# A change to a kernel

A Trainium2 kernel in Tile. Each change is traced through the code before it is run; then its result is given, and at the end why.

## The inputs

From the reference program:

~~~python
D_MODEL = 1024
BATCH = 1
SEQ = 512
DEPTH = 2
GRID_W = 64
CTX_LEN = 256
HEAD_DIM = 64
GROUP_W = D_MODEL // 4
N_HEADS = GROUP_W // HEAD_DIM
N_KV_HEADS = N_HEADS // 2
GQ = N_HEADS // N_KV_HEADS
KV_W = N_KV_HEADS * HEAD_DIM
IN_W = 5 * GROUP_W + 2 * (GROUP_W + 2 * KV_W)
SHORT_CONV = 3
CONF_CONV = 31
WINDOW = 128
Q_BLOCK = 128
N_EXPERTS = 16
EXPERT_FF = D_MODEL
CAPACITY_FACTOR = 2
ROPE_THETA = 10000.0
EPS = 1e-6
DEPTH_2 = 1
ROPE_THETA_2 = 500000.0
D_FF = 2816
MLA_HEADS = 8
MLA_Q_RANK = 256
MLA_KV_RANK = 128
MLA_NOPE = 64
MLA_ROPE = 32
MLA_V = 64
MLA_WIDTH = MLA_HEADS * MLA_V
DIFF_HEADS = 4
DIFF_HEAD_DIM = 64
DIFF_ROT = DIFF_HEAD_DIM // 4
DIFF_WIDTH = DIFF_HEADS * 2 * DIFF_HEAD_DIM
IN_SPLITS = (MLA_Q_RANK, MLA_KV_RANK, MLA_ROPE, DIFF_WIDTH, DIFF_WIDTH, DIFF_WIDTH, D_MODEL, D_MODEL)
IN_COLS = sum(IN_SPLITS)
_first_inputs = second_inputs
_narrow_inputs = second_inputs
_drawn_inputs = setup_inputs
def setup_inputs(seed=0):
    out = dict(first_inputs(seed))
    for name, value in second_inputs(seed + 1).items():
        if name != "x":
            out[name + "_2"] = value
    return out
def setup_inputs(seed=0):
    import zlib
    import numpy as np
    out = dict(_drawn_inputs(seed))
    spreads = {}
    factors = {'sink': 8.0,
     'q_norm_g': 8.0,
     'k_norm_g': 8.0,
     'diff_lam_q2_2': 7.208,
     'diff_lam_k2_2': 7.208}
    for name, (base, spread) in spreads.items():
        noise = np.random.default_rng([zlib.crc32(name.encode()), seed]).standard_normal(out[name].shape)
        drawn = base * np.exp(spread * noise) if base else spread * noise
        out[name] = __import__('jax').numpy.asarray(drawn.astype(out[name].dtype))
    for name, factor in factors.items():
        out[name] = (out[name] * factor).astype(out[name].dtype)
    return out
~~~

## The kernel

This version passes the check below. Parts that the changes do not touch are left out, as marked.

~~~python
from contextlib import ExitStack
import concourse.bass as bass
import concourse.tile as tile
from concourse import mybir
F32 = mybir.dt.float32
F32R = mybir.dt.float32r
BF = mybir.dt.bfloat16
I32 = mybir.dt.int32
U32 = mybir.dt.uint32
AF = mybir.ActivationFunctionType
ALU = mybir.AluOpType
AX = mybir.AxisListType
PSUM = bass.MemoryType.PSUM
DRAM = bass.MemoryType.DRAM
D = 1024
S = 512
C = 256
NX = 4
NC = 2
EPS = 1e-6
NW = 6
NW2 = 7
NEG = -1.0e30
TWO_PI = 6.283185307179586
LAM_INIT = 0.8 - 0.6
PI_PARTS = (6.28125, 0.0019350051879882812, 3.0199159819e-07)
PV = {}
# ... lines 28 to 35 left out
NPV = _n
CT = {}
# ... lines 38 to 44 left out
NCT = _n
RV = {}
# ... lines 47 to 50 left out
NRV = _n
def MARK(_):
    pass
class Kern:
    def __init__(self, tc, ctx, a):
        self.tc, self.nc, self.a = tc, tc.nc, a
        nc = self.nc
        self.const = ctx.enter_context(tc.tile_pool(name="const", bufs=1))
        self.xy = ctx.enter_context(tc.tile_pool(name="xy", bufs=2))
        self.wp = ctx.enter_context(tc.tile_pool(name="wp", bufs=NW))
        self.smp = ctx.enter_context(tc.tile_pool(name="smp", bufs=3))
        self.wx = None
        self.psa = ctx.enter_context(tc.tile_pool(name="psa", bufs=2, space=PSUM))
        self.psd = ctx.enter_context(tc.tile_pool(name="psd", bufs=2, space=PSUM))
        self.psb = ctx.enter_context(tc.tile_pool(name="psb", bufs=2, space=PSUM))
        self.dram = ctx.enter_context(tc.tile_pool(name="dram", bufs=1, space=DRAM))
# ... lines 67 to 72 left out
        self.cap = 2
        self.evn = 0
        self.load_consts()
    def nm(self, s):
        self.n += 1
        return f"{s}{self.n}"
    def phase(self, **pools):
        es = ExitStack()
        for name, bufs in pools.items():
            setattr(self, name, es.enter_context(self.tc.tile_pool(name=self.nm(name), bufs=bufs)))
        return es
    def w8(self, shape, dt=F32, s="w", pool=None):
        return (pool or self.wp).tile([128] + list(shape), dt, name=self.nm(s), tag="w")
    def one(self, pool, shape, dt=F32, s="o", bufs=None):
        return pool.tile([128] + list(shape), dt, name=self.nm(s), tag=s, bufs=bufs)
    def t2(self, shape=(512,), dt=F32, s="t"):
        return self.t2p.tile([128] + list(shape), dt, name=self.nm(s), tag="t2")
    def p3(self, shape=(768,), dt=F32, s="p"):
        return self.p3p.tile([128] + list(shape), dt, name=self.nm(s), tag="p3")
    def sm(self, w, tag, dt=F32, bufs=None):
        return self.smp.tile([128, w], dt, name=self.nm(tag), tag=tag, bufs=bufs)
    def pa(self, shape=(512,)):
        return self.psa.tile([128] + list(shape), F32, name=self.nm("pa"), tag="pa")
    def pd(self, shape=(512,)):
        return self.psd.tile([128] + list(shape), F32, name=self.nm("pd"), tag="pd")
    def pb(self, shape=(1024,)):
        return self.psb.tile([128] + list(shape), F32, name=self.nm("pb"), tag="pb")
    def load_consts(self):
        nc, a, const = self.nc, self.a, self.const
        self.pv = const.tile([128, NPV], F32, name="pv")
        nc.scalar.dma_start(out=self.pv, in_=a["pv"])
        self.ct = const.tile([128, NCT], F32, name="ct")
        nc.scalar.dma_start(out=self.ct, in_=a["cst"])
        self.rv = const.tile([128, NRV], F32, name="rv")
        nc.gpsimd.dma_start(out=self.rv, in_=a["rowv"].to_broadcast([128, NRV]))
        self.ident = self.ctv("ident")
        self.identb = const.tile([128, 128], BF, name="identb")
        nc.vector.tensor_copy(self.identb, self.ident)
        self.mgt = const.tile([128, 128], BF, name="mgtb")
        nc.vector.tensor_copy(self.mgt, self.ctv("mgt"))
        self.mlt = const.tile([128, 128], BF, name="mltb")
        nc.vector.tensor_copy(self.mlt, self.ctv("mlt"))
        self.junk = const.tile([128, 1024], BF, name="junk")
    def pvv(self, name, i0=0, n=None):
        o, w = PV[name]
        n = w - i0 if n is None else n
        return self.pv[:, o + i0:o + i0 + n]
    def ctv(self, name):
        o, w = CT[name]
        return self.ct[:, o:o + w]
    def rvv(self, name, i0=0, n=None):
        o, w = RV[name]
        n = w - i0 if n is None else n
        return self.rv[:, o + i0:o + i0 + n]
    def issue(self):
        shape, ap, kind = self.entries[self.nissued]
        pool = self.wp
        if kind == "x" and self.wx is not None and (self.nissued - self.w0) % (NW + NW2) >= NW:
            pool = self.wx
        t = self.w8(shape, pool=pool)
        self.nc.sync.dma_start(out=t, in_=ap)
        self.ring.append(t)
        self.nissued += 1
    def pump(self):
        while self.nissued < len(self.entries) and self.nissued - self.nfree < self.cap:
            if self.cap > NW and self.entries[self.nissued][2] != "x":
                break
            self.issue()
    def take(self):
        if not self.ring:
            self.issue()
        self.ntaken += 1
        return self.ring.pop(0)
    def rel(self, n):
        self.nfree += n
        self.pump()
    def take_hl(self, pool=None):
        nc = self.nc
        w = self.take()
        shape = list(w.shape[1:])
        hi = self.w8(shape, F32R, "wh", pool)
        lo = self.w8(shape, F32R, "wl", pool)
        n = shape[0] // 2
        for i, s in enumerate((slice(0, n), slice(n, None)) if n else (slice(None),)):
            nc.scalar.copy(hi[:, s], w[:, s])
            (nc.gpsimd if i else nc.vector).tensor_tensor(lo[:, s], w[:, s], hi[:, s].bitcast(F32), op=ALU.subtract)
        self.rel(1)
        return hi, lo
    def rsqrt(self, v, w):
        nc = self.nc
        y = self.sm(w, f"rsy{w}")
        t = self.sm(w, f"rst{w}")
        nc.vector.tensor_scalar(t.bitcast(I32), v.bitcast(I32), 1, None, op0=ALU.logical_shift_right)
        nc.vector.tensor_scalar(y.bitcast(I32), t.bitcast(I32), -1.0, float(0x5F3759DF),
                                op0=ALU.mult, op1=ALU.add)
        for _ in range(3):
            nc.vector.scalar_tensor_tensor(t, y, -0.5, v, op0=ALU.mult, op1=ALU.mult)
            nc.vector.tensor_tensor(t, t, y, op=ALU.mult)
            nc.vector.scalar_tensor_tensor(y, t, 1.5, y, op0=ALU.add, op1=ALU.mult)
        return y
    def rms_scale(self, src, nt):
        nc = self.nc
        ss = self.sm(nt, f"ss{nt}")
        for t in range(nt):
            nc.scalar.activation(out=self.junk, in_=src(t), func=AF.Square, accum_out=ss[:, t:t + 1])
        v = self.sm(nt, f"v{nt}")
        nc.vector.tensor_scalar(v, ss, 1.0 / D, EPS, op0=ALU.mult, op1=ALU.add)
        return self.rsqrt(v, nt)
    def split(self, src, hi, lo, eng=None):
        nc = self.nc
        nc.scalar.copy(hi, src)
        (eng or nc.gpsimd).tensor_tensor(lo, src, hi.bitcast(F32), op=ALU.subtract)
    def evac(self, out, in_):
        self.evn += 1
        if self.evn % 2:
            self.nc.scalar.copy(out, in_)
        else:
            self.nc.vector.tensor_copy(out, in_)
    def mm3(self, ps, l, r, first, last):
        nc = self.nc
        nc.tensor.matmul(ps, lhsT=l[0], rhs=r[0], start=first, stop=False)
        nc.tensor.matmul(ps, lhsT=l[0], rhs=r[1], start=False, stop=False)
        nc.tensor.matmul(ps, lhsT=l[1], rhs=r[0], start=False, stop=last)
    def norm_T(self, xs, nt, acol, bcol, hi, lo):
        nc = self.nc
        n = nt * 128
# ... lines 199 to 208 left out
    def mods_steps(self, rounds):
        nc = self.nc
        for l, r in rounds:
# ... lines 212 to 233 left out
            yield
    def mod(self, l, m, i):
        return self.mods[l][:, m, i * 8:(i + 1) * 8]
    def affine(self, l, m, which):
        a = self.const.tile([128, 8], F32, name=self.nm("aff"))
        self.nc.vector.scalar_tensor_tensor(a, self.mod(l, m, 3 * which + 1), 1.0,
                                            self.pvv("n2" if which else "n1", l * 8, 8),
                                            op0=ALU.add, op1=ALU.mult)
        return a
    def row_bcast(self, vec, out, halves=None):
        nc = self.nc
        for h in range(2):
            ps = self.pa()
            for j in range(4):
                k = 4 * h + j
                nc.tensor.matmul(ps[:, j * 128:(j + 1) * 128], lhsT=vec[:, k:k + 1].to_broadcast([128, 128]),
                                 rhs=self.ident, start=True, stop=True)
            self.evac(out[:, h * 512:(h + 1) * 512], ps)
    def dense_entries(self, name, l, n0, n1, shape):
        for i in range(n0, n1):
            src = self.a[name][l, i] if l is not None else self.a[name][i]
            if len(shape) == 2:
                src = src.rearrange("p (a b) -> p a b", a=shape[0])
            self.entries.append((list(shape), src, "d"))
    def ada_entry(self, l, r, k):
        self.entries.append(([2048], self.a["ada_w"][l * D + k * 128:l * D + (k + 1) * 128, r * 2048:(r + 1) * 2048], "a"))
    def expert_entries(self, l):
        for e in range(16):
            for nm in ("w_gate", "w_up", "w_down"):
                for q in range(4):
                    r0 = (l * 16 + e) * D + q * 256
                    self.entries.append(([2, 1024], self.a[nm][r0:r0 + 256, :].rearrange("(k p) f -> p k f", p=128), "x"))
# ... lines 266 to 283 left out
        def ffn(i):
            for f0, nf in ((0, 6), (6, 5)):
                for p in range(f0, f0 + nf):
                    self.dense_entries(f"f{i}g", None, p, p + 1, (8, 256))
                    self.dense_entries(f"f{i}u", None, p, p + 1, (8, 256))
                for h in range(2):
                    for q in range(3):
                        n = 4 if f0 == 0 or q < 2 else 2
                        r = (2 * f0 + 4 * q) * 128
                        self.entries.append(([n, 512], self.a[f"f{i}d"][r:r + n * 128, h * 512:(h + 1) * 512]
                                             .rearrange("(k p) f -> p k f", p=128), "d"))
# ... lines 295 to 305 left out
    def load_x(self, src, srcc):
        nc = self.nc
        if src is not None:
            self.x = [self.xy.tile([128, 2, 1024], F32, name=self.nm("x"), tag="xy") for _ in range(2)]
            for t in range(4):
                nc.scalar.dma_start(out=self.xt(t), in_=src[t * 128:(t + 1) * 128, :])
        if srcc is not None:
            self.xc = self.xy.tile([128, 2, 1024], F32, name=self.nm("xc"), tag="xyc", bufs=1)
            for t in range(2):
                nc.scalar.dma_start(out=self.ct_(t), in_=srcc[t * 128:(t + 1) * 128, :])
    def xt(self, t):
        return self.x[t // 2][:, t % 2]
    def ct_(self, t):
        return self.xc[:, t]
    def first_block(self):
        nc, a = self.nc, self.a
        self.load_x(a["x"], a["ctx"])
        self.sT = self.const.tile([128, 8, 32], F32, name="sT")
        nc.gpsimd.memset(self.sT, 0.0)
        nc.scalar.activation(out=self.sT[:, :, 0:2], in_=self.pvv("c").rearrange("p (k m) -> p k m", m=2), func=AF.Silu)
        self.mods = [self.const.tile([128, 2, 48], F32, name=f"mods{l}") for l in range(2)]
        self.pump()
        self.rope_angles()
        es = self.phase(t2p=4)
        for _ in self.mods_steps([(0, 0)]):
            pass
        es.close()
        for l in range(2):
            self.layer(l)
    def layer(self, l):
        nc = self.nc
        last = l == 1
        T = [(0, NX, self.xt), (1, NC, self.ct_)]
        es = self.phase(t2p=7, p3p=3, cu=1)
        ea = self.phase(att=1)
        eh = self.phase(hp=1)
        MARK("norm")
        hT = []
        for m, nt, src in T:
            A = self.affine(l, m, 0)
            B = self.mod(l, m, 0)
            r = self.rms_scale(src, nt)
            for t in range(nt):
                nc.vector.tensor_scalar(src(t), src(t), r[:, t:t + 1], None, op0=ALU.mult)
            n = nt * 128
            hi = self.one(self.hp, (8, n), F32R, f"hh{m}")
            lo = self.one(self.hp, (8, n), F32R, f"hl{m}")
            sel = lambda t: (lambda k: t[:, k])
            self.norm_T(src, nt, lambda k: A[:, k:k + 1], lambda k: B[:, k:k + 1], sel(hi), sel(lo))
            hT.append((sel(hi), sel(lo)))
        yT = [self.xy.tile([128, 4, 512], F32, name=self.nm("y"), tag="xy") for _ in range(2)]
        y = [lambda k: yT[k // 4][:, k % 4]]
        if not last:
            ycT = self.xy.tile([128, 8, 256], F32, name=self.nm("yc"), tag="xyc", bufs=1)
            y.append(lambda k: ycT[:, k])
        kq = self.qkv_group(l, hT, last)
        ep = self.phase(ptp=2)
        self.attn_window(l, kq, y[0])
        self.attn_global(l, kq, y[0])
        if not last:
            self.attn_ctx(l, kq, y[1])
        self.conv_group(l, hT, y, last)
        ep.close()
        eh.close()
        ea.close()
        T = T[:1] if last else T
        eo = self.phase(yo=1, wo=4)
        self.out_proj(l, y, T)
        eo.close()
        es.close()
        self.moe(l, T)
    def conv_group(self, l, hT, y, last):
        MARK("conv_group")
        nc = self.nc
        sets = [(0, 512)] if last else [(0, 512), (1, 256)]
        hb = self.sm(62, "hb")
        nc.vector.tensor_scalar(hb, self.pvv("cwb", l * 62, 62), 0.5, None, op0=ALU.mult)
        def two(w, m, n):
            out = []
            for q in range(2):
                pp = self.pd()
                for k in range(8):
                    self.mm3(pp[:, :n], [t[:, k, q * 128:(q + 1) * 128] for t in w],
                             [h(k) for h in hT[m]], k == 0, k == 7)
                out.append(pp)
            return out
        for ch in range(2):
            w = self.take_hl()
            for m, n in sets:
                pv, pg = two(w, m, n)
                th = self.t2((n,))
                nc.scalar.activation(out=th, in_=pg[:, :n], func=AF.Tanh, scale=0.5)
                u = self.t2((n,), s="u")
                nc.vector.scalar_tensor_tensor(u, th, 1.0, pv[:, :n], op0=ALU.add, op1=ALU.mult)
# ... lines 400 to 452 left out
    def qkv_group(self, l, hT, last):
# ... lines 454 to 458 left out
        V = self.one(self.att, (6, 2, 128), s="V")
        W = [self.take_hl() for _ in range(2)]
# ... lines 461 to 467 left out
        for kind in range(2):
            if kind == 1:
                W = [self.take_hl() for _ in range(2)]
# ... lines 471 to 537 left out
    def soft(self, ps, n, scale, sink=None, lam=None, pool=None):
        nc = self.nc
        mx = self.sm(2, "mx")
        for g in range(2):
            nc.vector.reduce_max(out=mx[:, g:g + 1], in_=ps[g][:, :n], axis=AX.X)
        ng = self.sm(2, "ng")
# ... lines 544 to 548 left out
        sm = self.sm(2, "sum")
        P = []
        for g in range(2):
            p = pool.tile([128, 512], F32, name=self.nm("P"), tag="p2") if pool else self.p3((768,), s="P")
# ... lines 553 to 560 left out
        rs = self.sm(2, "rs")
        nc.vector.reciprocal(out=rs, in_=sm)
# ... lines 563 to 574 left out
    def pT(self, P, n):
        nc = self.nc
        kc = n // 128
        PT = self.ptp.tile([128, kc, 256], F32, name=self.nm("PT"), tag="PT")
# ... lines 579 to 587 left out
    def pv_out(self, V, kind, PTs, kts, dst):
        nc = self.nc
        po = self.pa()
        kc = len(kts)
        for c in range(kc):
            for kv in range(2):
                nc.tensor.matmul(po[64 * kv:64 * kv + 64, 0:256], lhsT=V[:, kts[c], kind, kv * 64:(kv + 1) * 64],
                                 rhs=PTs[kv][:, c, :], start=(c == 0), stop=(c == kc - 1))
        for g in range(2):
            self.evac(dst(g), po[:, g * 128:(g + 1) * 128])
    def attn_window(self, l, kq, y):
        MARK("attn_window")
        nc = self.nc
        qT, _, kT, V = kq
        for n in range(4):
            lo, hi = max(0, n - 1), min(3, n + 1)
            nl = hi - lo + 1
            nk = 256 + nl * 128
            PTs = []
            for kv in range(2):
                ps = []
                for g in range(2):
                    p = self.pb()
                    q = qT[64 * g:64 * g + 64, 0, kv, n * 128:(n + 1) * 128]
                    k = kT[0][64 * g:64 * g + 64, kv, :]
                    nc.tensor.matmul(p[:, 0:256], lhsT=q, rhs=k[:, 512:768], start=True, stop=True)
                    for c in range(nl):
                        b = lo + c
                        o = p[:, 256 + c * 128:256 + (c + 1) * 128]
                        msk = None
                        if b == n - 1:
                            msk = self.mlt
                        elif b == n + 1:
                            msk = self.mgt
                        nc.tensor.matmul(o, lhsT=q, rhs=k[:, b * 128:(b + 1) * 128], start=True, stop=msk is None)
                        if msk is not None:
                            nc.tensor.matmul(o, lhsT=self.identb, rhs=msk, start=False, stop=True)
                    ps.append(p)
                P = self.soft(ps, nk, 0.125, self.rvv("sink", l * 4 + 2 * kv, 2))
                PTs.append(self.pT(P, nk))
            self.pv_out(V, 0, PTs, [4, 5] + list(range(lo, hi + 1)),
                        lambda g, n=n: y(4 + g)[:, n * 128:(n + 1) * 128])
    def attn_global(self, l, kq, y):
        MARK("attn_global")
        nc = self.nc
        qT, _, kT, V = kq
        for n in range(4):
            PTs = []
            for kv in range(2):
                ps = []
                for g in range(2):
                    p = self.pb()
                    q = qT[64 * g:64 * g + 64, 1, kv, n * 128:(n + 1) * 128]
                    k = kT[1][64 * g:64 * g + 64, kv, :]
                    nc.tensor.matmul(p[:, 0:512], lhsT=q, rhs=k[:, 0:512], start=True, stop=True)
                    nc.tensor.matmul(p[:, 512:768], lhsT=q, rhs=k[:, 512:768], start=True, stop=True)
                    ps.append(p)
                P = self.soft(ps, 768, 0.125)
                PTs.append(self.pT(P, 768))
            self.pv_out(V, 1, PTs, list(range(6)), lambda g, n=n: y(6 + g)[:, n * 128:(n + 1) * 128])
    def attn_ctx(self, l, kq, y):
        MARK("attn_ctx")
        nc = self.nc
        _, qcT, kT, V = kq
        for kind in range(2):
            for n in range(2):
                PTs = []
                for kv in range(2):
# ... lines 656 to 661 left out
                    P = self.soft(ps, 256, 0.125, self.rvv("sink", l * 4 + 2 * kv, 2) if kind == 0 else None)
                    PTs.append(self.pT(P, 256))
                self.pv_out(V, kind, PTs, [4, 5], lambda g, n=n, kind=kind: y(4 + 2 * kind + g)[:, n * 128:(n + 1) * 128])
    def out_proj(self, l, y, T):
        MARK("out_proj")
        nc = self.nc
        yh = []
        for m, nt, _ in T:
            n = nt * 128
            hi = self.one(self.yo, (8, n), F32R, f"yh{m}")
            lo = self.one(self.yo, (8, n), F32R, f"yl{m}")
            for k in range(8):
                self.split(y[m](k), hi[:, k], lo[:, k])
            yh.append((hi, lo))
        if l == 0:
            self.load_x(self.a["x"], self.a["ctx"])
        else:
            self.load_x(self.xsave, None)
        g1 = []
        for m, nt, _ in T:
            g = self.one(self.yo, (1024,), s=f"g1{m}")
            self.row_bcast(self.mod(l, m, 2), g)
            g1.append(g)
        Ws = [[self.take_hl(self.wo if h else None) for _ in range(2)] for h in range(2)]
        for h in range(2):
            W = Ws[h]
            for m, nt, src in T:
                for t in range(nt):
                    pp = self.pd()
                    for k in range(8):
                        self.mm3(pp, [z[:, k, t * 128:(t + 1) * 128] for z in yh[m]],
                                 [w[:, k % 4] for w in W[k // 4]], k == 0, k == 7)
                    f = self.t2()
                    nc.vector.tensor_tensor(f, pp, g1[m][:, h * 512:(h + 1) * 512], op=ALU.mult)
                    xs = src(t)[:, h * 512:(h + 1) * 512]
                    nc.gpsimd.tensor_tensor(xs, xs, f, op=ALU.add)
    def route(self, l, m, nt, src):
        MARK("route")
        nc = self.nc
        cap = nt * 128 // 8
        dup = 128 // cap
        n = nt * 128
        A = self.affine(l, m, 1)
        B = self.mod(l, m, 3)
        r = self.rms_scale(src, nt)
        xs = self.one(self.rt, (nt, 1024), s="xs")
        xd = self.dram.tile([n, 1024], F32, name=self.nm("xd"))
        for t in range(nt):
            x_ = xs[:, t]
            nc.vector.tensor_scalar(x_, src(t), r[:, t:t + 1], None, op0=ALU.mult)
            nc.scalar.dma_start(out=xd[t * 128:(t + 1) * 128, :], in_=x_)
        hT = self.one(self.rt, (8, n), s="h2T")
        for k in range(8):
            ps = self.pa()
            for t in range(nt):
                nc.tensor.transpose(ps[:, t * 128:(t + 1) * 128], xs[:, t, k * 128:(k + 1) * 128], self.ident)
            if k % 2:
                nc.vector.tensor_scalar(hT[:, k], ps[:, :n], A[:, k:k + 1], B[:, k:k + 1], op0=ALU.mult, op1=ALU.add)
            else:
                nc.scalar.activation(out=hT[:, k], in_=ps[:, :n], func=AF.Identity,
                                     scale=A[:, k:k + 1], bias=B[:, k:k + 1])
        lg = self.pa((nt, 16))
        for t in range(nt):
            for k in range(8):
                nc.tensor.matmul(lg[:, t], lhsT=hT[:, k, t * 128:(t + 1) * 128],
                                 rhs=self.pvv("router", (l * 8 + k) * 16, 16), start=(k == 0), stop=(k == 7))
        aff = self.sm(nt * 16, f"af{nt}").rearrange("p (t e) -> p t e", t=nt)
        mx = self.sm(nt, f"amx{nt}")
        nc.vector.tensor_reduce(out=mx, in_=lg, axis=AX.X, op=ALU.max)
        nc.vector.tensor_tensor(aff, lg, mx[:, :, None].to_broadcast([128, nt, 16]), op=ALU.subtract)
        nc.scalar.activation(out=aff, in_=aff, func=AF.Exp)
        sm = self.sm(nt, f"asm{nt}")
        nc.vector.tensor_reduce(out=sm, in_=aff, axis=AX.X, op=ALU.add)
        rs = self.sm(nt, f"ars{nt}")
        nc.vector.reciprocal(out=rs, in_=sm)
        nc.vector.tensor_tensor(aff, aff, rs[:, :, None].to_broadcast([128, nt, 16]), op=ALU.mult)
        pt = self.pa()
        for t in range(nt):
            nc.tensor.transpose(pt[0:16, t * 128:(t + 1) * 128], aff[:, t], self.ident)
        wk = self.t2((n,), s="wk")
        nc.vector.tensor_copy(wk[0:16], pt[0:16, :n])
        vals = self.sm(128, f"vals{m}", bufs=1)
        idx = self.sm(cap, f"idx{m}", U32, bufs=1)
        for i in range(cap // 8):
            o = vals[0:16, i * 8:(i + 1) * 8]
            nc.vector.max(out=o, in_=wk[0:16])
            nc.vector.max_index(out=idx[0:16, i * 8:(i + 1) * 8], in_max=o, in_values=wk[0:16])
            nc.vector.match_replace(out=wk[0:16], in_to_replace=o, in_values=wk[0:16], imm_value=-1.0)
        ixf = self.sm(128, f"ixf{m}", bufs=1)
        nc.vector.tensor_copy(ixf[0:16].rearrange("p (d c) -> p d c", d=dup),
                              idx[0:16, None, :].to_broadcast([16, dup, cap]))
        nc.vector.tensor_copy(vals[0:16, cap:].rearrange("p (d c) -> p d c", d=dup - 1),
                              vals[0:16, None, 0:cap].to_broadcast([16, dup - 1, cap]))
        pt = self.pa()
        nc.tensor.transpose(pt[:, 0:16], ixf[0:16], self.ident[0:16, 0:16])
        nc.tensor.transpose(pt[:, 16:32], vals[0:16], self.ident[0:16, 0:16])
        ig = self.sm(32, f"ig{m}", bufs=1)
        nc.vector.tensor_copy(ig, pt[:, 0:32])
        gi = self.sm(16, f"gi{m}", I32, bufs=1)
        nc.vector.tensor_scalar(gi, ig[:, 0:16], float(dup), self.ctv("half" if dup == 2 else "quar"),
                                op0=ALU.mult, op1=ALU.add)
        return dict(A=A, B=B, ig=ig, gi=gi, xd=xd, dup=dup, cap=cap, m=m, nt=nt)
    def gather(self, R, e):
        nc = self.nc
        dup, cap = R["dup"], R["cap"]
        w = 1024 // dup
        g = self.t2((w,), s="gat")
        nc.gpsimd.indirect_dma_start(
            out=g, out_offset=None, in_=R["xd"].rearrange("t (h w) -> (t h) w", h=dup),
            in_offset=bass.IndirectOffsetOnAxis(ap=R["gi"][:, e:e + 1], axis=0))
        nj = w // 128
        ps = self.pa()
        for j in range(nj):
            nc.tensor.transpose(ps[:, j * 128:(j + 1) * 128], g[:, j * 128:(j + 1) * 128], self.ident)
        X = self.t2((8, cap), s="X")
        Xv = X.rearrange("p (h j) c -> p h j c", h=dup)
        pv = ps[:, :w].rearrange("p (j h c) -> p h j c", j=nj, h=dup)
        bc = lambda v: v.rearrange("p (h j) -> p h j", h=dup)[:, :, :, None].to_broadcast([128, dup, nj, cap])
        nc.vector.tensor_tensor(Xv, pv, bc(R["A"]), op=ALU.mult)
        nc.vector.tensor_tensor(Xv, Xv, bc(R["B"]), op=ALU.add)
        return X
    def expert_up(self, R, X, Wg, Wu):
        nc = self.nc
        dup, cap = R["dup"], R["cap"]
        w = 1024 // dup
        pp = self.pb((2, 512)) if dup == 2 else self.pd((2, 256))
        for i, W in enumerate((Wg, Wu)):
# ... lines 789 to 796 left out
    def expert_T(self, R, s):
        nc = self.nc
        dup, cap = R["dup"], R["cap"]
        w = 1024 // dup
        nj = w // 128
        pt = self.pa()
        for j in range(nj):
            nc.tensor.transpose(pt[:, j * 128:(j + 1) * 128], s[:, j * 128:(j + 1) * 128], self.ident)
        hT = self.t2((nj, dup, cap), s="hT")
        self.evac(hT.rearrange("p j h c -> p (j h c)"), pt[:, :w])
        return hT
    def expert_down(self, R, e, hT, Wd, Y, g2):
        nc = self.nc
        dup, cap = R["dup"], R["cap"]
        w = 1024 // dup
        nj = w // 128
        py = self.pd()
# ... lines 814 to 817 left out
        per = dup
        o = (e % per) * cap
        for h in range(dup):
            sl = slice(h * cap, (h + 1) * cap)
            nc.vector.scalar_tensor_tensor(Y[o:o + cap, h * w:(h + 1) * w], py[sl, 0:w], R["ig"][sl, 16 + e:17 + e],
                                           g2[sl, h * w:(h + 1) * w], op0=ALU.mult, op1=ALU.mult)
    def combine(self, R, e, Y, src):
        nc = self.nc
        dup, cap, nt = R["dup"], R["cap"], R["nt"]
        n = nt * 128
        yh = self.one(self.yp, (2, 1024), F32R, "Yh")
        self.split(Y, yh[:, 0], yh[:, 1])
        oh = self.t2((n,), F32R, s="oh")
        for d in range(dup):
            sl = slice(d * cap, (d + 1) * cap)
            ee = e - dup + 1 + d
            nc.vector.tensor_scalar(oh[sl], self.iota[sl, :n], R["ig"][sl, ee:ee + 1], None, op0=ALU.is_equal)
        for t in range(nt):
            ps = self.pb()
            for h in range(2):
                for i in range(2):
                    nc.tensor.matmul(ps[:, h * 512:(h + 1) * 512], lhsT=oh[:, t * 128:(t + 1) * 128],
                                     rhs=yh[:, i, h * 512:(h + 1) * 512], start=(i == 0), stop=(i == 1))
            nc.vector.tensor_tensor(src(t), src(t), ps, op=ALU.add)
    def moe(self, l, T):
        MARK("moe")
        nc = self.nc
        ew = self.phase(wx=NW2)
        self.w0 = self.nfree
        es = self.phase(t2p=10)
        er = self.phase(rt=1)
        R, g2 = [], []
        for m, nt, src in T:
            R.append(self.route(l, m, nt, src))
        er.close()
        ey = self.phase(yp=1)
        self.iota = self.one(self.yp, (512,), s="iota")
        nc.gpsimd.iota(self.iota, pattern=[[1, 512]], base=0, channel_multiplier=0, allow_small_or_imprecise_dtypes=True)
        for m, nt, src in T:
            g = self.one(self.yp, (1024,), s=f"g2{m}")
            self.row_bcast(self.mod(l, m, 5), g)
            g2.append(g)
        MARK("experts")
        Y = [None, None]
        self.cap = NW + NW2
        self.pump()
        X = [self.gather(r, 0) for r in R]
        pend = []
        for e in range(16):
            Wg = [self.take() for _ in range(4)]
            Wu = [self.take() for _ in range(4)]
            ss = [self.expert_up(R[0], X[0], Wg, Wu)]
            Xn = [self.gather(R[0], e + 1)] if e < 15 else []
            for f in pend:
                f()
            pend = []
            if len(R) > 1:
                ss.append(self.expert_up(R[1], X[1], Wg, Wu))
                if e < 15:
                    Xn.append(self.gather(R[1], e + 1))
            self.rel(8)
            X = Xn
            Wd = [self.take() for _ in range(4)]
            for r, s_ in zip(R, ss):
                m = r["m"]
                if e % r["dup"] == 0:
                    Y[m] = self.one(self.yp, (1024,), s=f"Y{m}", bufs=2 - m)
                self.expert_down(r, e, self.expert_T(r, s_), Wd, Y[m], g2[m])
                if r is R[-1]:
                    self.rel(4)
                if e % r["dup"] == r["dup"] - 1:
                    pend.append(lambda r=r, e=e, y_=Y[m], src=T[m][2]: self.combine(r, e, y_, src))
        for f in pend:
            f()
        self.wx = None
        self.cap = 2
        self.pump()
        if l == 0:
            self.xsave = self.dram.tile([512, 1024], F32, name="xsave")
            for t in range(4):
                nc.scalar.dma_start(out=self.xsave[t * 128:(t + 1) * 128, :], in_=self.xt(t))
        ey.close()
        es.close()
        ew.close()
    def rope_angles(self):
        MARK("rope_angles")
        nc, const = self.nc, self.const
        es = self.phase(rp=1)
# ... lines 906 to 931 left out
        for name, o, h in (("mla", 0, 16), ("diff", 16, 8)):
            c = const.tile([128, 4, 2, h], F32, name=f"rc{name}")
            z = const.tile([128, 4, 2, h], F32, name=f"rs{name}")
# ... lines 935 to 945 left out
        self.lam = const.tile([128, 1], F32, name="lamb")
        nc.vector.tensor_tensor(self.lam, le[:, 0:1], le[:, 1:2], op=ALU.subtract)
        nc.vector.tensor_scalar(self.lam, self.lam, LAM_INIT, None, op0=ALU.add)
        self.sub8 = const.tile([128, 1], F32, name="sub8")
        nc.vector.tensor_scalar(self.sub8, self.pvv("subln"), 1.0 - LAM_INIT, None, op0=ALU.mult)
        es.close()
    def rotate(self, which, t, src, dst, nh, h):
        nc = self.nc
        c, z = self.rot[which]
        w = 2 * h
        t1 = self.t2((nh, w), s="r1")
        t2 = self.t2((nh, w), s="r2")
        nc.vector.tensor_tensor(t1, src, c[:, t].rearrange("p a i -> p (a i)")[:, None, :].to_broadcast([128, nh, w]), op=ALU.mult)
        for i in range(2):
            nc.vector.tensor_tensor(t2[:, :, i * h:(i + 1) * h], src[:, :, (1 - i) * h:(2 - i) * h],
                                    z[:, t, i, None, :].to_broadcast([128, nh, h]), op=ALU.mult)
        nc.gpsimd.tensor_tensor(dst, t1, t2, op=ALU.add)
    def normed_T(self, gain):
        nc = self.nc
        r = self.rms_scale(self.xt, NX)
        hi = self.one(self.hp, (8, 512), F32R, "hh")
        lo = self.one(self.hp, (8, 512), F32R, "hl")
        es = self.phase(xsp=1)
        xs = self.one(self.xsp, (4, 1024), s="xs")
        for t in range(NX):
            nc.vector.tensor_scalar(xs[:, t], self.xt(t), r[:, t:t + 1], None, op0=ALU.mult)
        self.norm_T(lambda t: xs[:, t], NX, lambda k: self.pvv(gain, k, 1), None, lambda k: hi[:, k], lambda k: lo[:, k])
        es.close()
        return hi, lo
    def row_norm(self, name, out):
        MARK("row_norm")
        nc = self.nc
        r = self.rms_scale(self.xt, NX)
        es = self.phase(rw=1)
        g = self.one(self.rw, (1024,), s="row")
        nc.gpsimd.dma_start(out=g, in_=self.a[name].to_broadcast([128, 1024]))
        for t in range(NX):
            nc.vector.scalar_tensor_tensor(out(t), self.xt(t), r[:, t:t + 1], g, op0=ALU.mult, op1=ALU.mult)
        es.close()
    def ffn(self, gain):
        MARK("ffn")
        nc = self.nc
        es = self.phase(t2p=8, hp=1)
        hT = self.normed_T(gain)
# ... lines 990 to 992 left out
        for nf in (12, 10):
# ... lines 994 to 1005 left out
            for h in range(2):
                acc = [self.pb((2, 512)) for _ in range(2)]
                for q in range(3):
                    n = min(4, nf - 4 * q)
                    W = self.take_hl()
# ... lines 1011 to 1020 left out
    def mix(self):
        MARK("mix")
        nc = self.nc
        es = self.phase(t2p=6, hp=1)
        hT = self.normed_T("mixn")
        save = self.dram.tile([512, 1024], F32, name="xsave2")
# ... lines 1027 to 1030 left out
        qk = [self.xy.tile([128, 4, 512], F32, name=self.nm("dT"), tag="xy") for _ in range(2)]
        Vd = self.xy.tile([128, 4, 512], F32, name="Vd", tag="xyc", bufs=1)
        y8 = lambda pool, dt, s: pool.tile([128, 4, 512], dt, name=self.nm(s), tag="y8")
        def z_group(n, tail):
            W = [self.take_hl() for _ in range(2)]
            for t in range(NX):
                pp = self.pd()
                hh = [h[:, :, t * 128:(t + 1) * 128] for h in hT]
                for k in range(8):
                    self.mm3(pp[:, :n], [h[:, k] for h in hh], [w[:, k % 4] for w in W[k // 4]], k == 0, k == 7)
                tail(t, pp)
# ... lines 1042 to 1044 left out
        V = self.one(self.mp, (4, 512), s="V")
# ... lines 1046 to 1075 left out
        W = self.take_hl()
# ... lines 1077 to 1092 left out
        W = self.take_hl()
# ... lines 1094 to 1106 left out
        ep = self.phase(ptp=2, p2p=3)
        for n in range(4):
            nk = (n + 1) * 128
            for p in range(4):
# ... lines 1111 to 1115 left out
                P = self.soft([s_[:, 0], s_[:, 1]], nk, 96.0 ** -0.5, pool=self.p2p)
                PT = self.pT(P, nk)
# ... lines 1118 to 1124 left out
        def tail_qk(i):
            def f(t, pp):
                o = self.t2(s="dq")
                nc.scalar.copy(o, pp)
                v = lambda a: a.rearrange("p (h d) -> p h d", h=8)[:, :, 0:16]
                self.rotate("diff", t, v(pp), v(o), 8, 8)
                pt = self.pd((4, 128))
                for j in range(4):
                    nc.tensor.transpose(pt[:, j], o[:, j * 128:(j + 1) * 128], self.ident)
                self.evac(qk[i][:, :, t * 128:(t + 1) * 128], pt)
            return f
# ... lines 1136 to 1141 left out
        eo = self.phase(op=4)
        y1 = [y8(self.op, F32R, "y1") for _ in range(2)]
        part = [y8(self.op, F32, "part") for _ in range(2)]
        ep = self.phase(ptp=2, p2p=4, dq=1)
        for n in range(4):
            nk = (n + 1) * 128
            po = self.pa((4, 128))
            for h in range(4):
# ... lines 1150 to 1154 left out
                P = self.soft([s_[:, 0], s_[:, 1]], nk, 0.125, lam=self.lam, pool=self.p2p)[0]
# ... lines 1156 to 1158 left out
                PT = self.ptp.tile([128, 4, 128], F32, name=self.nm("PT"), tag="PT")
# ... lines 1160 to 1198 left out
        def merge(j, th, pp):
            nc.vector.scalar_tensor_tensor(th, th, 1.0, pp, op0=ALU.add, op1=ALU.mult)
            nc.gpsimd.tensor_tensor(th, th, part[j // 4][:, j % 4], op=ALU.add)
            self.split(th, *[m[:, j % 4] for m in mg[j // 4]])
        gated(y1, merge)
        MARK("out2")
        for h in range(2):
            W = [self.take_hl() for _ in range(2)]
# ... lines 1207 to 1216 left out
    def second_block(self):
        self.row_norm("final_g", self.xt)
        self.ffn("f1n")
        self.mix()
        self.ffn("f2n")
        es = self.phase(fin=1)
        o = self.one(self.fin, (4, 1024), s="fo")
        self.row_norm("final_norm", lambda t: o[:, t])
        for t in range(NX):
            self.nc.sync.dma_start(out=self.a["out"][t * 128:(t + 1) * 128, :], in_=o[:, t])
        es.close()
def body(tc, a):
    with ExitStack() as ctx:
        K = Kern(tc, ctx, a)
        K.all_entries()
        K.first_block()
        K.second_block()
def layout(i):
    import numpy as np
    f = np.float32
    def part(v):
        return np.ascontiguousarray(v).reshape(-1, 128).T
# ... lines 1239 to 1247 left out
    rt = i["router_w"].reshape(2, 8, 128, 16).transpose(2, 0, 1, 3).reshape(128, 256)
# ... lines 1249 to 1264 left out
    k = dict(ident=np.eye(128), mgt=np.where(j[None] > j[:, None], NEG, 0.0), mlt=np.where(j[None] < j[:, None], NEG, 0.0),
             cos=tok(np.cos(ang)), sin=tok(np.sin(ang) * sgn),
             half=(j // 64)[:, None], quar=(j // 32)[:, None], invf=np.tile(np.concatenate(iv), (128, 1)))
# ... lines 1268 to 1282 left out
    wo = i["w_out"]
# ... lines 1284 to 1288 left out
    wo = np.stack(rows, 1)
# ... lines 1290 to 1295 left out
    def stat(w, per):
        k = w.shape[0] // 128
        n = w.shape[1] // per
        return np.ascontiguousarray(w.reshape(k, 128, n, per).transpose(2, 1, 0, 3).reshape(n, 128, k * per))
    def mov(w, per, kk=4):
        k = w.shape[0] // 128
        n = w.shape[1] // per
        return np.ascontiguousarray(w.reshape(k // kk, kk, 128, n, per).transpose(3, 0, 2, 1, 4).reshape(n * (k // kk), 128, kk * per))
# ... lines 1304 to 1319 left out
def kernel(**inputs):
    import numpy as np
    import concourse.bacc as bacc
    from concourse.bass_utils import run_bass_kernel_spmd
    arrays = {n: np.ascontiguousarray(v) for n, v in layout({n: np.asarray(v) for n, v in inputs.items()}).items()}
    nc = bacc.Bacc("TRN2", target_bir_lowering=False, num_devices=1)
    a = {n: nc.dram_tensor(n, v.shape, mybir.dt.from_np(v.dtype), kind="ExternalInput").ap() for n, v in arrays.items()}
    a["out"] = nc.dram_tensor("out", (S, D), F32, kind="ExternalOutput").ap()
    with tile.TileContext(nc) as tc:
        body(tc, a)
    r = run_bass_kernel_spmd(nc, [arrays], core_ids=[0])
    return r.results[0]["out"].reshape(1, S, D)
~~~

## The check

Each version is built for the chip and then run in the instruction-level simulator with its race detector on. The run must end, and the outputs must be finite and agree with the reference within bounds. A version can fail by a data race, a semaphore race, a deadlock, NaN or inf, wrong values, a read of memory that it has not written, or a refusal by the build. The simulator fills memory that was never written with NaN and refuses most reads of bytes that still belong to an earlier tile. Tile gives a tile its slot at its first write; tiles of one tag take their slots in the order in which the code first writes them, while other ready work may be reordered; a deadlock over slots is found when the kernel is built.

## Change 1, to the kernel above

~~~diff
--- before.py
+++ after.py
@@ -336,7 +336,7 @@
         nc = self.nc
         last = l == 1
         T = [(0, NX, self.xt), (1, NC, self.ct_)]
-        es = self.phase(t2p=7, p3p=3, cu=1)
+        es = self.phase(t2p=7)
         ea = self.phase(att=1)
         eh = self.phase(hp=1)
         MARK("norm")
@@ -359,7 +359,7 @@
             ycT = self.xy.tile([128, 8, 256], F32, name=self.nm("yc"), tag="xyc", bufs=1)
             y.append(lambda k: ycT[:, k])
         kq = self.qkv_group(l, hT, last)
-        ep = self.phase(ptp=2)
+        ep = self.phase(ptp=2, p3p=3, cu=1)
         self.attn_window(l, kq, y[0])
         self.attn_global(l, kq, y[0])
         if not last:
@@ -369,11 +369,11 @@
         eh.close()
         ea.close()
         T = T[:1] if last else T
-        eo = self.phase(yo=1, wo=4)
-        self.out_proj(l, y, T)
+        eo = self.phase(yo=1, wo=3, rt=2)
+        R = self.out_proj(l, y, T)
         eo.close()
         es.close()
-        self.moe(l, T)
+        self.moe(l, T, R)
     def conv_group(self, l, hT, y, last):
         MARK("conv_group")
         nc = self.nc
@@ -665,81 +665,86 @@
     def out_proj(self, l, y, T):
         MARK("out_proj")
         nc = self.nc
-        yh = []
-        for m, nt, _ in T:
-            n = nt * 128
-            hi = self.one(self.yo, (8, n), F32R, f"yh{m}")
-            lo = self.one(self.yo, (8, n), F32R, f"yl{m}")
-            for k in range(8):
-                self.split(y[m](k), hi[:, k], lo[:, k])
-            yh.append((hi, lo))
         if l == 0:
             self.load_x(self.a["x"], self.a["ctx"])
         else:
             self.load_x(self.xsave, None)
-        g1 = []
+        yh, g1 = [], []
         for m, nt, _ in T:
-            g = self.one(self.yo, (1024,), s=f"g1{m}")
+            n = nt * 128
+            g = self.one(self.yo, (1024,), s=f"g1{m}", bufs=1)
             self.row_bcast(self.mod(l, m, 2), g)
             g1.append(g)
-        Ws = [[self.take_hl(self.wo if h else None) for _ in range(2)] for h in range(2)]
-        for h in range(2):
-            W = Ws[h]
-            for m, nt, src in T:
-                for t in range(nt):
+            hi = self.one(self.yo, (8, n), F32R, f"yh{m}", bufs=1)
+            lo = self.one(self.yo, (8, n), F32R, f"yl{m}", bufs=1)
+            for k in range(8):
+                self.split(y[m](k), hi[:, k], lo[:, k], (nc.vector, nc.gpsimd)[k % 2])
+            yh.append((hi, lo))
+            if m == 0:
+                Ws = [[self.take_hl(self.wo if h else None) for _ in range(2)] for h in range(2)]
+        R = [self.route_init(l, m, nt) for m, nt, _ in T]
+        for m, nt, src in T:
+            for t in range(nt):
+                MARK("out_proj")
+                for h in range(2):
                     pp = self.pd()
                     for k in range(8):
                         self.mm3(pp, [z[:, k, t * 128:(t + 1) * 128] for z in yh[m]],
-                                 [w[:, k % 4] for w in W[k // 4]], k == 0, k == 7)
+                                 [w[:, k % 4] for w in Ws[h][k // 4]], k == 0, k == 7)
                     f = self.t2()
                     nc.vector.tensor_tensor(f, pp, g1[m][:, h * 512:(h + 1) * 512], op=ALU.mult)
                     xs = src(t)[:, h * 512:(h + 1) * 512]
                     nc.gpsimd.tensor_tensor(xs, xs, f, op=ALU.add)
-    def route(self, l, m, nt, src):
-        MARK("route")
-        nc = self.nc
+                MARK("route")
+                self.route_tile(l, R[m], t, src(t))
+            self.route_top(R[m])
+        return R
+    def route_init(self, l, m, nt):
         cap = nt * 128 // 8
-        dup = 128 // cap
         n = nt * 128
-        A = self.affine(l, m, 1)
-        B = self.mod(l, m, 3)
-        r = self.rms_scale(src, nt)
-        xs = self.one(self.rt, (nt, 1024), s="xs")
-        xd = self.dram.tile([n, 1024], F32, name=self.nm("xd"))
-        for t in range(nt):
-            x_ = xs[:, t]
-            nc.vector.tensor_scalar(x_, src(t), r[:, t:t + 1], None, op0=ALU.mult)
-            nc.scalar.dma_start(out=xd[t * 128:(t + 1) * 128, :], in_=x_)
-        hT = self.one(self.rt, (8, n), s="h2T")
+        return dict(A=self.affine(l, m, 1), B=self.mod(l, m, 3), cap=cap, dup=128 // cap, m=m, nt=nt,
+                    xd=self.dram.tile([n, 1024], F32, name=self.nm("xd")),
+                    wk=self.one(self.rt, (n,), s=f"wk{m}", bufs=1))
+    def route_tile(self, l, R, t, x):
+        nc = self.nc
+        m = R["m"]
+        ss = self.sm(1, "ss1")
+        nc.scalar.activation(out=self.junk, in_=x, func=AF.Square, accum_out=ss)
+        v = self.sm(1, "v1")
+        nc.vector.tensor_scalar(v, ss, 1.0 / D, EPS, op0=ALU.mult, op1=ALU.add)
+        r = self.rsqrt(v, 1)
+        xs = self.one(self.rt, (8, 128), s="xs")
+        nc.vector.tensor_scalar(xs.rearrange("p k c -> p (k c)"), x, r, None, op0=ALU.mult)
+        nc.scalar.dma_start(out=R["xd"][t * 128:(t + 1) * 128, :], in_=xs.rearrange("p k c -> p (k c)"))
+        hT = self.one(self.rt, (8, 128), s="h2T")
+        for k4 in range(2):
+            ps = self.pa((4, 128))
+            for j in range(4):
+                nc.tensor.transpose(ps[:, j], xs[:, 4 * k4 + j], self.ident)
+            for j in range(4):
+                k = 4 * k4 + j
+                A, B = R["A"][:, k:k + 1], R["B"][:, k:k + 1]
+                if j % 2:
+                    nc.vector.tensor_scalar(hT[:, k], ps[:, j], A, B, op0=ALU.mult, op1=ALU.add)
+                else:
+                    nc.scalar.activation(out=hT[:, k], in_=ps[:, j], func=AF.Identity, scale=A, bias=B)
+        lg = self.pa((16,))
         for k in range(8):
-            ps = self.pa()
-            for t in range(nt):
-                nc.tensor.transpose(ps[:, t * 128:(t + 1) * 128], xs[:, t, k * 128:(k + 1) * 128], self.ident)
-            if k % 2:
-                nc.vector.tensor_scalar(hT[:, k], ps[:, :n], A[:, k:k + 1], B[:, k:k + 1], op0=ALU.mult, op1=ALU.add)
-            else:
-                nc.scalar.activation(out=hT[:, k], in_=ps[:, :n], func=AF.Identity,
-                                     scale=A[:, k:k + 1], bias=B[:, k:k + 1])
-        lg = self.pa((nt, 16))
-        for t in range(nt):
-            for k in range(8):
-                nc.tensor.matmul(lg[:, t], lhsT=hT[:, k, t * 128:(t + 1) * 128],
-                                 rhs=self.pvv("router", (l * 8 + k) * 16, 16), start=(k == 0), stop=(k == 7))
-        aff = self.sm(nt * 16, f"af{nt}").rearrange("p (t e) -> p t e", t=nt)
-        mx = self.sm(nt, f"amx{nt}")
-        nc.vector.tensor_reduce(out=mx, in_=lg, axis=AX.X, op=ALU.max)
-        nc.vector.tensor_tensor(aff, lg, mx[:, :, None].to_broadcast([128, nt, 16]), op=ALU.subtract)
-        nc.scalar.activation(out=aff, in_=aff, func=AF.Exp)
-        sm = self.sm(nt, f"asm{nt}")
-        nc.vector.tensor_reduce(out=sm, in_=aff, axis=AX.X, op=ALU.add)
-        rs = self.sm(nt, f"ars{nt}")
-        nc.vector.reciprocal(out=rs, in_=sm)
-        nc.vector.tensor_tensor(aff, aff, rs[:, :, None].to_broadcast([128, nt, 16]), op=ALU.mult)
-        pt = self.pa()
-        for t in range(nt):
-            nc.tensor.transpose(pt[0:16, t * 128:(t + 1) * 128], aff[:, t], self.ident)
-        wk = self.t2((n,), s="wk")
-        nc.vector.tensor_copy(wk[0:16], pt[0:16, :n])
+            nc.tensor.matmul(lg, lhsT=hT[:, k], rhs=self.pvv("router", (l * 8 + k) * 16, 16), start=(k == 0), stop=(k == 7))
+        ng = self.sm(1, "amx")
+        nc.vector.tensor_reduce(out=ng, in_=lg, axis=AX.X, op=ALU.max)
+        nc.vector.tensor_scalar(ng, ng, -1.0, None, op0=ALU.mult)
+        aff = self.sm(16, "aff")
+        sm = self.sm(1, "asm")
+        nc.scalar.activation(out=aff, in_=lg, func=AF.Exp, bias=ng, accum_out=sm)
+        nc.vector.reciprocal(out=sm, in_=sm)
+        nc.vector.tensor_scalar(aff, aff, sm, None, op0=ALU.mult)
+        pt = self.pa((128,))
+        nc.tensor.transpose(pt[0:16], aff, self.ident)
+        nc.vector.tensor_copy(R["wk"][0:16, t * 128:(t + 1) * 128], pt[0:16])
+    def route_top(self, R):
+        nc = self.nc
+        m, cap, dup, wk = R["m"], R["cap"], R["dup"], R["wk"]
         vals = self.sm(128, f"vals{m}", bufs=1)
         idx = self.sm(cap, f"idx{m}", U32, bufs=1)
         for i in range(cap // 8):
@@ -760,7 +765,7 @@
         gi = self.sm(16, f"gi{m}", I32, bufs=1)
         nc.vector.tensor_scalar(gi, ig[:, 0:16], float(dup), self.ctv("half" if dup == 2 else "quar"),
                                 op0=ALU.mult, op1=ALU.add)
-        return dict(A=A, B=B, ig=ig, gi=gi, xd=xd, dup=dup, cap=cap, m=m, nt=nt)
+        R.update(ig=ig, gi=gi)
     def gather(self, R, e):
         nc = self.nc
         dup, cap = R["dup"], R["cap"]
@@ -839,17 +844,13 @@
                     nc.tensor.matmul(ps[:, h * 512:(h + 1) * 512], lhsT=oh[:, t * 128:(t + 1) * 128],
                                      rhs=yh[:, i, h * 512:(h + 1) * 512], start=(i == 0), stop=(i == 1))
             nc.vector.tensor_tensor(src(t), src(t), ps, op=ALU.add)
-    def moe(self, l, T):
+    def moe(self, l, T, R):
         MARK("moe")
         nc = self.nc
         ew = self.phase(wx=NW2)
         self.w0 = self.nfree
         es = self.phase(t2p=10)
-        er = self.phase(rt=1)
-        R, g2 = [], []
-        for m, nt, src in T:
-            R.append(self.route(l, m, nt, src))
-        er.close()
+        g2 = []
         ey = self.phase(yp=1)
         self.iota = self.one(self.yp, (512,), s="iota")
         nc.gpsimd.iota(self.iota, pattern=[[1, 512]], base=0, channel_multiplier=0, allow_small_or_imprecise_dtypes=True)
~~~

### Trace

1. The diff, hunk by hunk.
- `layer`, top: `phase(t2p=7, p3p=3, cu=1)` becomes `phase(t2p=7)`.
- `layer`, after `qkv_group`: `p3p=3, cu=1` now open together with `ptp=2`.
- `layer`, end: `wo=4` becomes `wo=3`; a pool `rt=2` opens; `out_proj` returns `R`, which goes to `moe`.
- `out_proj`: `load_x` moves ahead of the splits of `y`; `g1`, `yh`, `yl` get `bufs=1`; splits alternate between Vector and GpSimd; `Ws` is taken inside the `m == 0` trip; the loop becomes m, t, h, with `route_tile` per t and `route_top` per m.
- `route` becomes `route_init`, `route_tile`, `route_top`: tags `xs`, `h2T`, `wk{m}` in `rt`; small tags `ss1`, `v1`, `amx`, `aff`, `asm`; PSUM tag `pa`.
- `route_top`: `R.update(ig=ig, gi=gi)` replaces the returned dict.
- `moe`: takes `R`, and drops its own `rt` pool and routing loop.

2. Pool lifetimes. The open order is now es, ea, eh, ep, and the closes are ep, eh, ea, then eo and es. This is last in, first out. `p3` is called on a printed line only in `soft`, which `attn_window` calls after `ep` opens. Parts of `qkv_group` and `conv_group` are left out, so a use of `p3` or `cu` inside the unseen part of `qkv_group` cannot be read; none of its printed lines names either. `out_proj` uses neither after `ep.close()`.

3. Space in `out_proj` for layer 0, per partition. `yo` holds g1 at 4096 × 2, yh0/yl0 at 16384 × 2, and yh1/yl1 at 8192 × 2, which is 57344 bytes, as before. `wo` goes from 4 × 8192 to 3 × 8192. `rt` adds xs 2 × 4096, h2T 2 × 4096, wk0 2048, and wk1 1024, which is 19456. Removed at this point are p3p, 3 × 3072 = 9216, and cu, whose size is in left-out lines. The net is 19456 − 8192 − 9216 = +2048 less cu. The growth is small at most, and the full total cannot be formed.

4. `load_x` ahead of the splits. Do the new `x` tiles and the old `yT` tiles block one another? Both use tag `xy` with `bufs=2`, and `yT` holds both slots. The DMA that first writes the new `x` needs a `yT` release, which follows the splits. Those splits write `yo` tiles and need no new `xy` slot, so they are ready work that may go ahead of the DMA. The case of `xyc` with `ycT` is the same, through the m = 1 splits. Those come after the `Ws` code, but need only `yo` tiles and `ycT`, not `Ws`. No cycle forms here.

5. Weights for h = 0. `Ws = [[self.take_hl(self.wo if h else None) for _ in range(2)] for h in range(2)]`. With h = 0, `pool` is None, so `w8` uses `wp`, which has `NW = 6` slots. Two calls put down hi, lo, hi, lo: 4 slots. Raw tiles from `take` use the other 2 slots while `cap = 2`, and each is freed by its own copies and subtracts. That fits: 4 + 2 = 6.

6. Weights for h = 1. Does `wo=3` hold what is put there? Inside `take_hl`:
`hi = self.w8(shape, F32R, "wh", pool)` and `lo = self.w8(shape, F32R, "wl", pool)`; `w8` ends with `tag="w"`. The names differ, but the tag is one. Pool `wo` has 3 slots for tag "w".
- Trip 1: hi0 takes slot 0, lo0 slot 1.
- Trip 2: hi1 takes slot 2, and lo1 needs a fourth slot.
lo1 can be written only after hi0, lo0 or hi1 is released.

7. When is one of these three released? The readers are in the m, t, h loop: `[w[:, k % 4] for w in Ws[h][k // 4]]`. For h = 1, k = 0..3 read hi0 and lo0; k = 4..7 read hi1 and lo1. This repeats for t = 0..3 of m = 0, and in layer 0 for t = 0, 1 of m = 1. So hi0 and lo0 are last read in the final token tile, not the first.
- t = 0, h = 1: k = 0..3 can run. At k = 4, `mm3` runs `lhsT=l[0], rhs=r[0]` with hi1, then `lhsT=l[0], rhs=r[1]` with lo1. lo1 has no slot, so this accumulation group cannot finish.
- lo1's slot waits for the last reader of hi0, at m = 1, t = 1, h = 1, k = 3.

8. Can reordering let that last reader run first? Each group takes a `pd` tile, `psd` has `bufs=2`, and one tag's tiles are first written in code order. The `pp` of t = 0, h = 1 stays live: its reader `nc.vector.tensor_tensor(f, pp, ...)` needs k = 7. The group of t = 1, h = 0 may use the other bank. t = 1, h = 1 may then start in the freed bank, with its k = 0..3. At that point both banks hold unfinished h = 1 groups, and t = 2 has no bank. Its k = 0..3 reads of hi0 and lo0 never take place, so neither tile is released. hi1 fares no better: each of its later groups needs a bank too.
The cycle: lo1's write waits for a release of a `wo` slot; the release waits for matmuls of later token tiles; those wait for a `pd` bank; the bank waits for groups that read lo1.

9. Could the old loop order have saved it? Under h outermost, all four tiles were live together as well, and the pool had four slots. In layer 1, `T` has only m = 0, with the same four live tiles.

10. The remaining places. `route_tile`: `pa((4, 128))` is 2048 bytes, one bank, and the four transposes go to disjoint columns. `lg` is evacuated by the max and by the Exp activation, with `bias=ng` of [128, 1] in SBUF; `accum_out=sm` is written before the reciprocal reads it. `pt[0:16]` takes a [128, 16] transpose; Vector copies it into `wk` columns t × 128, and all nt column ranges are filled before `route_top` reads `wk[0:16]`. `xs` as [128, 8, 128] flattens to the 1024 columns of `xd` in order.

11. The split engines. GpSimd and Vector read `y` and `hi` in SBUF; neither touches PSUM, which the Trainium skill forbids to GpSimd. `R` carries A, B, xd, dup, cap, m, nt, then ig and gi, so `gather`, `expert_down` and `combine` find every key. These places close.

12. Weighing. The one fault found is `wo=3` for four simultaneously live tiles of tag "w". It holds on every schedule, already in layer 0, and the cycle over slots is found when the kernel is built. The space growth of step 3 is at most 2 KiB and probably offset by cu; unseen uses of `p3` or `cu` remain unread. The forecast is a deadlock over slots.

Verdict before the run: it deadlocks (chance of passing: 3 in 100).

### Result

The version deadlocked.

~~~text
DeadlockException: Deadlock detected!
Tile wl674_3307 (needed by I-3309, InstTensorTensor from kernel.py::158) is waiting for a slot of tag 'w' of pool 'wo654' (bufs=3); all of that tag's slots are held by wh670_3298, wh673_3306, wl671_3299.
Tile w675_3312 (needed by I-3313, InstDMACopy from kernel.py::133) is waiting for a slot of tag 'w' of pool 'wp' (bufs=6); all of that tag's slots are held by w669_3296, w672_3304, wh664_3282, wh667_3290, wl665_3283, wl668_3291.
Tile pd706_3496 (needed by I-3497, InstMatmult from kernel.py::193) is waiting for a slot of tag 'pd' of pool 'psd' (bufs=2); all of that tag's slots are held by pd689_3381, pd704_3468.
If the tiles on a line above must be live at the same time, raise bufs= for their tag or give some of them another tag.
  line 1329, in kernel: with tile.TileContext(nc) as tc:
~~~

## Trying a fix

Steps 6 to 8 found it: wl674 is lo1, refused a `wo654` slot while wh670, wl671 and wh673 hold all three; pd689 and pd704 keep pd706 out. The wait of w675 on `wp` follows from raw w672. A repair is to supply a fourth slot in `wo`.

~~~diff
--- before.py
+++ after.py
@@ -370,5 +370,5 @@
         ea.close()
         T = T[:1] if last else T
-        eo = self.phase(yo=1, wo=3, rt=2)
+        eo = self.phase(yo=1, wo=4, rt=2)
         R = self.out_proj(l, y, T)
         eo.close()
~~~

Four slots hold hi0, lo0, hi1 and lo1 together, so every h = 1 group can finish and return its `pd` bank. The risk is space: 8192 more bytes per partition put `out_proj` 10240 bytes, less the unread size of `cu`, above the old version by step 3's count. A fault hidden behind the deadlock in the per-tile routing is possible, but step 10 found none, so a pass is likely. Chance of passing: 88 in 100.

The patched version was refused by the build.

~~~text
ValueError: Not enough space for pool "rt655" with 19 kb per partition, max_allocated=0 in MemoryType.SB. There was 14.15625 kb per partition left
  Pool allocated at kernel.py:82
  line 1330, in kernel: body(tc, a)
  line 1230, in body: with ExitStack() as ctx:
~~~

### A second try, on top of the first

The first cause was right, but its patch fell short: the fourth `wo` slot spent space that the change had given to `rt`. The build asks 19 kb per partition for rt655 and has 14.15625 kb left, 4.84375 kb too little; with `wo=3` there were 8 kb more. `rt=2` gives `xs` and `h2T` two slots of 4096 bytes each, and `wk0` and `wk1` add 3072 bytes: 19456 in all. One slot less for only one of the two tags leaves 15 kb, still too much. One slot less for both leaves 11 kb. The four weight tiles must be live together, whereas successive tiles of `xs` or `h2T` need not be, so `rt` can give way.

~~~diff
--- before.py
+++ after.py
@@ -370,5 +370,5 @@
         ea.close()
         T = T[:1] if last else T
-        eo = self.phase(yo=1, wo=4, rt=2)
+        eo = self.phase(yo=1, wo=4, rt=1)
         R = self.out_proj(l, y, T)
         eo.close()
~~~

`rt` now takes 11264 bytes, 11 kb, against 14.15625 kb left. The next `xs` waits for the transposes and the `xd` store of the last one, and the next `h2T` for the router matmuls; neither needs a later tile, so one slot each closes no cycle. `moe` needs no more space than before. What remains is a fault in the routing values or an order over `pa` that two failed builds have not shown. Chance of passing: 88 in 100.

The patched version passed the check.

The pass confirms that four slots in `wo` break the cycle and that 11 kb for `rt` fit; `rt=1` was not run with `wo=3`, and the patched version was not run on a chip. It cures the fault and gives up the second slot of `xs` and `h2T`, an overlap of successive token tiles. In the first try, "follows from raw w672" is false: w672 is the look-ahead load, and w669 feeds the subtract into wl674.

## Why change 1 failed

The rule comes from the first message: a tile waits until its tag has a free slot, so tiles that must be live together need as many slots. The kernel before the change was protected by `wo=4`. The second rule comes from the second message: pools open together share the space of a partition, so a slot restored to one pool has to fit beside `rt`. Before the change, routing had its `rt` in `moe`, after the pools of `out_proj` had closed.

On a chip. The build stops while the instructions are being ordered, so no program exists and nothing reaches a chip.

The trace in hindsight. The forecast was right; steps 6 and 7 decided it. Step 8 reaches the right cycle but is false in "t = 1, h = 1 may then start in the freed bank" and in "both banks hold unfinished h = 1 groups". Counting names, `pd689` is t = 0, h = 1, `pd704` is t = 1, h = 0, and the waiting `pd706` is t = 1, h = 1. `pd704` likely stays held because its `f`, tag `t2`, may be first written only after the `f` of `pd689`. Step 3's missing total mattered only to the repair: with four slots in `wo`, the build had 14.15625 kb left for `rt`. Step 2's open point on `p3` and `cu` is settled by the pass of the patched version, which keeps their new place.

To carry over. When a change lowers a pool's `bufs` or reorders a loop so that more of its tiles stay live, count the tiles of one tag that must be live together, here hi and lo alike; when a slot is put back, add up the bytes of all the pools open with it.
